# A change to a kernel

A Trainium2 kernel in raw Bass. Each change is traced through the code before it is run; then its result is given, and at the end why.

## The inputs

From the reference program:

~~~python
D_MODEL = 1024
BATCH = 1
SEQ = 256
DEPTH = 1
DEC_BATCH = 1
DEC_SEQ = 512
PAST_LEN = 128
GLA_HEADS = 4
GLA_DK = 64
GLA_DV = 128
GLA_GATE_RANK = 16
GLA_TAU = 16.0
GLA_CHUNK = 64
DIFF_HEADS = 4
DIFF_DH = 64
DIFF_DV = 2 * DIFF_DH
Q_BLOCK = 128
ROPE_THETA = 10000.0
N_EXPERTS = 16
EC_FACTOR = 2
D_EXPERT = 2 * D_MODEL
RMS_EPS = 1e-6
GLA_QK = GLA_HEADS * GLA_DK
GLA_V = GLA_HEADS * GLA_DV
DIFF_QK = DIFF_HEADS * 2 * DIFF_DH
DIFF_V = DIFF_HEADS * DIFF_DV
MIX_WIDTH = GLA_V + DIFF_V
IN_SIZES = (GLA_QK, GLA_QK, GLA_V, GLA_V, GLA_GATE_RANK, GLA_GATE_RANK, DIFF_QK, DIFF_QK, DIFF_V)
IN_WIDTH = sum(IN_SIZES)
kernel_name = "hymba_gla_diffattn_ec_moe_encoder"
_drawn_inputs = setup_inputs
def setup_inputs(seed: int = 0) -> dict:
    key = jax.random.key(seed)
    ks = jax.random.split(key, 24)
    f32 = jnp.float32
    nrm = lambda k, shape, scale: jax.random.normal(k, shape, f32) * scale
    gain = lambda k, n: 1.0 + 0.01 * jax.random.normal(k, (DEPTH, n), f32)
    return {
        "x_prompt": jax.random.normal(ks[0], (BATCH, SEQ, D_MODEL), f32),
        "x_sample": jax.random.normal(ks[1], (DEC_BATCH, DEC_SEQ, D_MODEL), f32),
        "norm1_g": gain(ks[2], D_MODEL),
        "w_in": nrm(ks[3], (DEPTH, D_MODEL, IN_WIDTH), D_MODEL ** -0.5),
        "gla_wg_f": nrm(ks[4], (DEPTH, GLA_GATE_RANK, GLA_QK), GLA_GATE_RANK ** -0.5),
        "gla_bg_f": nrm(ks[5], (DEPTH, GLA_QK), 0.1),
        "gla_wg_b": nrm(ks[6], (DEPTH, GLA_GATE_RANK, GLA_QK), GLA_GATE_RANK ** -0.5),
        "gla_bg_b": nrm(ks[7], (DEPTH, GLA_QK), 0.1),
        "gla_norm_g": gain(ks[8], GLA_DV),
        "qk_norm_q": gain(ks[9], DIFF_DH),
        "qk_norm_k": gain(ks[10], DIFF_DH),
        "lambda_q1": nrm(ks[11], (DEPTH, DIFF_DH), 0.1),
        "lambda_k1": nrm(ks[12], (DEPTH, DIFF_DH), 0.1),
        "lambda_q2": nrm(ks[13], (DEPTH, DIFF_DH), 0.1),
        "lambda_k2": nrm(ks[14], (DEPTH, DIFF_DH), 0.1),
        "diff_norm_g": gain(ks[15], DIFF_DV),
        "w_out": nrm(ks[16], (DEPTH, MIX_WIDTH, D_MODEL), MIX_WIDTH ** -0.5),
        "norm2_g": gain(ks[17], D_MODEL),
        "w_router": nrm(ks[18], (DEPTH, D_MODEL, N_EXPERTS), D_MODEL ** -0.5),
        "w_gate": nrm(ks[19], (DEPTH, N_EXPERTS, D_MODEL, D_EXPERT), D_MODEL ** -0.5),
        "w_up": nrm(ks[20], (DEPTH, N_EXPERTS, D_MODEL, D_EXPERT), D_MODEL ** -0.5),
        "w_down": nrm(ks[21], (DEPTH, N_EXPERTS, D_EXPERT, D_MODEL), D_EXPERT ** -0.5),
    }
def setup_inputs(seed=0):
    import zlib
    import numpy as np
    out = dict(_drawn_inputs(seed))
    spreads = {}
    factors = {'norm1_g': 3.751,
     'gla_bg_f': 3.957,
     'gla_bg_b': 3.818,
     'gla_norm_g': 28.106,
     'qk_norm_q': 5.307,
     'qk_norm_k': 6.133,
     'lambda_k2': 2.758,
     'diff_norm_g': 97.638,
     'norm2_g': 17.052}
    for name, (base, spread) in spreads.items():
        noise = np.random.default_rng([zlib.crc32(name.encode()), seed]).standard_normal(out[name].shape)
        drawn = base * np.exp(spread * noise) if base else spread * noise
        out[name] = __import__('jax').numpy.asarray(drawn.astype(out[name].dtype))
    for name, factor in factors.items():
        out[name] = (out[name] * factor).astype(out[name].dtype)
    return out
~~~

## The kernel

This version passes the check below. Parts that the changes do not touch are left out, as marked.

~~~python
from contextlib import ExitStack
import numpy as np
import concourse.bass as bass
from concourse import mybir
from concourse.alu_op_type import AluOpType as ALU
ACT = mybir.ActivationFunctionType
F32 = mybir.dt.float32
F32R = mybir.dt.float32r
U32 = mybir.dt.uint32
AX_X = mybir.AxisListType.X
P = 128
D = 1024
KD = D // P
T_PROMPT, T_SAMPLE = 256, 512
TOK = T_PROMPT + T_SAMPLE
NT = TOK // P
GROUPS = ((0, 2), (2, 4))
HEADS = 4
DK, DV = 64, 128
# ... lines 20 to 22 left out
SL = 512
C_QK, C_V, C_OG, C_LR = 0, 512, 1024, 1536
C_DQ, C_DK, C_DV = 1568, 2080, 2592
SLICES = (C_QK, C_V, C_DQ, C_OG, C_DK, C_DV)
FIRST = 2
BODY = 4 * NT
ORDER = (2, 3, 4, 5, 0, 1)
POS = {t: p for p, t in enumerate(ORDER)}
FILL = {1: [("unit", 0, 0)], 3: [("unit", 1, 0)],
        5: [("turn", 2, 0)], 6: [("turn", 3, 0)], 7: [("half", 2, 0)], 8: [("half", 3, 0)], 9: [("turn", 4, 0)],
# ... lines 33 to 40 stand in the diff
LAST_BANK = {(0, 0): 4, (0, 1): 5, (1, 0): 6, (1, 1): 1}
EPS = 1e-6
TAU = 16.0
LAM_INIT = 0.2
NE = 16
FE = 2 * D
CAP_P, CAP_S = 2 * T_PROMPT // NE, 2 * T_SAMPLE // NE
CAP = CAP_P + CAP_S
# ... lines 49 to 60 left out
def tile_at(i):
    return ORDER[i % NT] if i >= BODY - NT else i % NT
def roped_at(i):
    h, t = i // NT, i % NT
    v0 = h // 2 * NT
    if h % 2 == 0:
        return {3: (v0,), 4: (v0 + 1,), 5: (v0 + 2,)}.get(t, ())
    return {1: (v0 + 3, v0 + 4), 2: (v0 + 5,)}.get(t, ())
# ... lines 69 to 91 left out
class Chain:
    def __init__(self, eng, sem):
        self.eng, self.sem, self.n, self.base = eng, sem, 0, 0
# ... lines 95 to 99 left out
    def link(self, ins):
        self.mark(ins)
        self.own()
def build(nc, a, y_prompt, y_sample, h2_prompt, h2_sample):
    ctx = ExitStack()
    with ctx:
        def sb(name, shape, dt=F32):
            return ctx.enter_context(nc.sbuf_tensor(name, shape, dt))
        def sem(name):
            return ctx.enter_context(nc.semaphore(name))
        ps = ctx.enter_context(nc.psum_tensor("ps", [P, 8, 512], F32))
# ... lines 111 to 119 left out
        slice_raw = [at(f"slice_raw{j}", 16384 * (j + 1), [P, KD, SL]) for j in range(2)]
# ... lines 121 to 142 left out
        X = at("X", 139264, [P, NT, D])
# ... lines 144 to 173 left out
        ident = at("ident", 220160, [P, P])
# ... lines 175 to 192 left out
        topv = tabf[0:GR, 0:CAP_S]
        topi = tabf[0:GR, 64:64 + CAP_S].bitcast(U32)
        valr = tabf[0:CAP_S, 128:128 + CAP_S]
        idxr = tabf[0:CAP_S, 192:192 + CAP_S]
# ... lines 197 to 202 left out
        cand = at("cand", 211360, [P, 2 * CAP_S])
# ... lines 204 to 209 left out
        s_first, s_const = sem("gain_and_identity_loaded"), sem("constants_loaded")
        s_wrg, s_cand, s_clear, s_wr, s_eps, s_zero = sem("router_scaled"), sem("candidates_ready"), sem("tables_cleared"), sem("router_loaded"), sem("epsilon_written"), sem("states_cleared")
# ... lines 212 to 217 stand in the diff
        s_woh, s_wol = sem("w_out_high_part"), sem("w_out_low_part")
        s_late = sem("late_constants_loaded")
        s_dve, s_act, s_pool = sem("dve_step"), sem("act_step"), sem("pool_step")
# ... lines 221 to 234 left out
        s_s, s_mx, s_p, s_w, s_wt, s_wtc, s_pv, s_pvc = (sem(n) for n in
# ... lines 236 to 243 left out
        s_mt, s_mta, s_mtd, s_op, s_x1 = (sem(n) for n in
            ("mix_turned", "mixT_from_act", "mixT_from_dve", "out_projected", "residual_added"))
        s_rt2, s_hn2, s_tr2, s_h2a, s_h2d = (sem(n) for n in
# ... lines 247 to 250 left out
        s_vals = sem("top_values_listed")
        s_top, s_topT, s_route = sem("top_ready"), sem("top_turned"), sem("routes_ready")
# ... lines 253 to 302 left out
        def turn_bank(t):
            return fill_bank(("dturn", t, 0)) if ("dturn", t, 0) in FILLED else 0
        def diff_bank(t, f):
            x = ("dhalf", t, f)
# ... lines 307 to 317 left out
        def fill_read(x):
            p = POS[x[1]]
            return {"unit": (s_free_a, n_free_a - NT + 1 + p), "turn": (s_mla, p + 1), "dturn": (s_mtd, p + 1), "dhalf": (s_x1, 2 * p + x[2] + 1),
                    "half": (s_xa, HALVES.index(x) + 1 if x in HALVES else 0)}[x[0]]
        ATT = [(g, h, t) for g in (1, 0) for t in range(GROUPS[g][1]) for h in range(HEADS)]
        block = ctx.enter_context(nc.Block())
        @block.sync
        def _(sp):
            def load_rows(t):
                src = a["x_prompt"][0] if t < 2 else a["x_sample"][0]
                r = t if t < 2 else t - 2
                sp.dma_start(X[:, t, :], src[r * P:(r + 1) * P, :]).then_inc(s_x[t], 16)
            def load_slice(n):
                src = a["w_in"][0][:, SLICES[n]:SLICES[n] + SL].rearrange("(k p) n -> p k n", p=P)
# ... lines 332 to 338 stand in the diff
                         .rearrange("(k p) n -> p k n", p=P)).then_inc(s_wlr, 16)
            load_slice(1)
            with nc.allow_non_contiguous_dma(reason="256 gate biases, one a partition and head"):
                sp.dma_start(bg[0:DK, :], a["gla_bg_f"][0].rearrange("(h d) -> d h", d=DK)).then_inc(s_const, 16)
                sp.dma_start(bg[DK:P, :], a["gla_bg_b"][0].rearrange("(h d) -> d h", d=DK)).then_inc(s_const, 16)
            sp.dma_start(tabs[:].rearrange("p a b c -> p (a b c)"), a["rot"]).then_inc(s_const, 16)
            sp.dma_start(scanm[:], a["scan_mask"]).then_inc(s_const, 16)
            sp.dma_start(pmask[:].rearrange("p a b -> p (a b)"), a["pair_mask"]).then_inc(s_const, 16)
            with nc.allow_non_contiguous_dma(reason="two gains a partition"):
                sp.dma_start(ogc[:, 0:1], a["gla_norm_g"].rearrange("o p -> p o")).then_inc(s_const, 16)
                sp.dma_start(ogc[:, 1:2], a["diff_norm_g"].rearrange("o p -> p o")).then_inc(s_const, 16)
            for m, name in enumerate(("lambda_q1", "lambda_k1", "lambda_q2", "lambda_k2")):
                sp.dma_start(lamv[:, m, :], a[name][0:1, :].broadcast_to([P, DK])).then_inc(s_const, 16)
            for m, name in ((0, "qk_norm_q"), (2, "qk_norm_k")):
                sp.dma_start(gains[:, m, :], a[name][0:1, :].broadcast_to([P, DK])).then_inc(s_const, 16)
                for lo, hi in ((0, 32), (32, 0)):
                    sp.dma_start(gains[:, m + 1, lo:lo + 32], a[name][0:1, hi:hi + 32].broadcast_to([P, 32]))\
                        .then_inc(s_const, 16)
            for n in range(2, len(SLICES)):
                sp.wait_ge(s_unit, slice_end(n - 2))
                load_slice(n)
            def load_w_out(f):
                sp.dma_start(slice_raw[f][:], a["w_out"][0][:, f * SL:(f + 1) * SL]
                             .rearrange("(k p) n -> p k n", p=P)).then_inc(s_wout[f], 16)
            sp.wait_ge(s_unit, slice_end(len(SLICES) - 2))
            load_w_out(0)
            for t in ORDER[:4]:
                sp.wait_ge(s_unit, unit_of("tok", len(SLICES) - 1, t) + 1)
                load_rows(t)
            sp.wait_ge(s_unit, len(UNITS))
# ... lines 369 to 371 left out
            sp.dma_start(gnorm2[:], a["norm2_g"][0:1, :].broadcast_to([P, D])).then_inc(s_late, 16)
            sp.wait_ge(s_s, 1)
            sp.dma_start(wr[:], a["w_router"][0].rearrange("(k p) e -> p k e", p=P)).then_inc(s_wr, 16)
            with nc.allow_non_contiguous_dma(reason="1024 gains, eight a partition"):
                sp.dma_start(gcol[:], a["norm2_g"][0].rearrange("(k p) -> p k", p=P)).then_inc(s_wr, 16)
            def load_tile(n):
# ... lines 378 to 381 left out
                src = a[{"g": "w_gate", "u": "w_up", "d": "w_down"}[kind]][0][e, rows, cols]
                sp.dma_start(raw[:, n % RAW, :].rearrange("p (k c) -> p k c", k=2 if kind == "d" else 4),
                             src.rearrange("(k p) c -> p k c", p=P)).then_inc(s_land[n % RAW], 16)
            sp.wait_ge(s_mixa, NT)
            load_tile(5)
            sp.wait_ge(s_s, len(ATT))
            load_tile(6)
            load_tile(7)
            sp.wait_ge(s_pv, len(ATT))
            for n in range(3):
                load_tile(n)
            def store_rows(t):
                dst = y_prompt[0] if t < 2 else y_sample[0]
                r = t if t < 2 else t - 2
                sp.wait_ge(s_x1, 2 * (POS[t] + 1))
                sp.dma_start(dst[r * P:(r + 1) * P, :], X[:, t, :]).then_inc(s_out, 16)
            def store_h2(t):
                p = POS[t]
                sp.wait_ge(s_hn2, p + 1)
                rows = h2_prompt[t * P:(t + 1) * P, :] if t < 2 else h2_sample[(t - 2) * P:(t - 1) * P, :]
                sp.dma_start(rows, hn[:, p % 2, :]).then_inc(s_h2w[p % 2], 16)
# ... lines 403 to 405 left out
            sp.wait_ge(s_mt, NT)
# ... lines 407 to 411 left out
            for n in range(RAW, NTI):
                sp.wait_ge(s_wl, n - RAW + 1)
                load_tile(n)
            sp.wait_ge(s_out, 16 * NT)
            sp.wait_ge(s_add, 32 * NE)
            for b in range(2):
                sp.wait_ge(s_h2w[b], 16 * (NT // 2))
        @block.gpsimd
        def _(pool):
            ch = Chain(pool, s_pool)
# ... lines 422 to 468 left out
            def gather_sample(e):
                pool.indirect_dma_start(out=XE[0:CAP_S, :], out_offset=None, in_=h2_sample,
                                        in_offset=bass.IndirectOffsetOnAxis(ap=sidx[0:CAP_S, e:e + 1], axis=0))\
                    .then_inc(s_gat, 16)
            def gather_prompt(e):
                pool.indirect_dma_start(out=XE[CAP_S:CAP, :], out_offset=None, in_=h2_prompt,
# ... lines 475 to 480 left out
            def add_rows(e):
# ... lines 482 to 486 left out
                pool.indirect_dma_start(out=y_sample[0],
                                        out_offset=bass.IndirectOffsetOnAxis(ap=sidx[0:CAP_S, e:e + 1], axis=0),
                                        in_=Ys[e % 2][0:CAP_S, :], in_offset=None, compute_op=ALU.add)\
# ... lines 490 to 494 left out
            pool.wait_ge(s_clear, 2)
            pool.wait_ge(s_top, CAP_S // 8)
            pool.tensor_copy(valr[0:NE, :], topv[0:NE, :])
            pool.tensor_copy(valr[32:32 + NE, :], topv[32:32 + NE, ::-1]).then_inc(s_vals, 1)
            pool.wait_ge(s_lg, NT)
            pool.memset(XTh[0][:, :, CAP:P].bitcast(F32), 0.0)
            pool.memset(XTl[0][:, :, CAP:P].bitcast(F32), 0.0)
            for j in range(2):
# ... lines 503 to 522 left out
        def _(pe):
            def bank(b):
                return ps[:, b, :]
            def turn_norm(t):
# ... lines 527 to 529 left out
                for k in range(KD):
                    mm = pe.transpose(ps[:, 4 + 2 * (t % 2) + k // 4, (k % 4) * P:(k % 4 + 1) * P],
                                      hn[:, t % 2, k * P:(k + 1) * P], ident[:])
# ... lines 533 to 640 left out
            pe.transpose(ps[:, 2, 0:KD], grow[:], ident[0:KD, 0:KD]).then_inc(s_gt, 1)
# ... lines 642 to 682 left out
            def fill(x):
# ... lines 684 to 688 left out
                if kind == "unit":
                    unit("tok", len(SLICES) - 1, t)
                elif kind == "turn":
                    pe.wait_ge(s_mixa, POS[t] + 1)
                    for k in range(4):
                        mm = pe.transpose(ps[:, bank_, k * P:(k + 1) * P], OA[:, k, t, :], ident[:])
                    mm.then_inc(s_mta_a, 1)
                elif kind == "dturn":
                    diff_turned(t)
                elif kind == "dhalf":
# ... lines 699 to 701 left out
            def gla_half(t, f, bank_, last):
                pe.wait_ge(s_mla, POS[t] + 1)
# ... lines 704 to 709 left out
            def diff_turned(t):
                pe.wait_ge(s_mix, POS[t] + 1)
                for k in range(4):
                    mm = pe.transpose(ps[:, turn_bank(t), k * P:(k + 1) * P], OD[:, t, k * P:(k + 1) * P], ident[:])
                mm.then_inc(s_mt, 1)
            def diff_half(v, f, first=4):
                pe.wait_ge(s_mtd, POS[v] + 1)
                for k in range(4, KD):
                    pe.wait_ge(s_woh, KD * f + k + 1)
                    pe.wait_ge(s_wol, KD * f + k + 1)
# ... lines 720 to 725 stand in the diff
                    t0, n = GROUPS[g]
                    if i >= 2:
                        pe.wait_ge(s_p, 2 * (i - 1))
# ... lines 729 to 734 left out
                if i < len(ATT):
                    for x in FILL.get(i, ()):
                        fill(x)
                if 3 <= i < len(ATT) + 3:
                    v = i - 3
                    n = GROUPS[ATT[v][0]][1]
# ... lines 741 to 744 left out
                        pe.wait_ge(s_wtc, v)
                    for k in range(n):
# ... lines 747 to 752 stand in the diff
                if i >= 4:
                    v = i - 4
                    g, h, t = ATT[v]
# ... lines 756 to 758 left out
                        pe.wait_ge(s_pvc, v)
                    for k in range(n):
# ... lines 761 to 776 stand in the diff
                    pe.wait_ge(s_wrg, 1)
                for k in range(KD):
                    if k % 4 == 0:
                        pe.wait_ge(s_h2d if k else s_h2a, p + 1)
# ... lines 781 to 791 stand in the diff
            router_logits(3)
            rows_turned(5)
            router_logits(4)
            pe.wait_ge(s_pvc, len(ATT))
            gla_half(0, 1, LAST_BANK[0, 1], None)
            router_logits(5)
# ... lines 798 to 801 left out
            for j in range(2):
                mm = pe.transpose(ps[0:GR, 7, (2 + j) * P:(3 + j) * P], afft[:, j].rearrange("p g e -> p (g e)"), ident[:])
            mm.then_inc(s_afT, 1)
            gla_half(1, 1, LAST_BANK[1, 1], None)
            pe.wait_ge(s_mtd, POS[0] + 1)
# ... lines 807 to 809 left out
            diff_half(1, 0, None)
            rows_turned(0)
# ... lines 812 to 822 stand in the diff
            mm.then_inc(s_afT, 1)
            def keep_busy(n):
# ... lines 825 to 831 stand in the diff
                    pe.wait_ge(s_gat, 32 * (e + 1))
                elif e >= 1:
                    pe.wait_ge(s_xtl, 2 * e + 1)
                for k in range(4 * half, 4 * half + 4):
                    mm = pe.transpose(ps[:, rows_bank(e, half), (k % 4) * CAP:(k % 4 + 1) * CAP],
                                      XE[0:CAP, k * P:(k + 1) * P], ident[0:CAP, 0:CAP])
# ... lines 838 to 910 left out
        def _(act):
            ch = Chain(act, s_act)
            act.preload_act_table_set("sqrt_and_others")
            act.dma_start(ident[:], a["ident"]).then_inc(s_first, 16)
            act.dma_start(grow[:], a["norm1_g"][0].rearrange("(k p) -> k p", p=P)).then_inc(s_first, 16)
            def root(out, sums, done):
                act.activation(out, sums, ACT.Sqrt, scale=1.0 / D, bias=eps[:, 0:1]).then_inc(done, 1)
# ... lines 918 to 932 stand in the diff
            def copy_unit(kind, s, t):
                u = unit_of(kind, s, t)
                b = unit_bank(u)
                act.wait_ge(s_unit, u + 1)
                if kind == "qk":
                    t0, n = (0, T_PROMPT) if t == 0 else (T_PROMPT, T_SAMPLE)
                    dst, sc = (Q, DK ** -0.5) if s < 2 else (K, 1.0)
                    for half in range(2):
                        h = 2 * (s % 2) + half
                        src = ps[half * DK:(half + 1) * DK, b, 0:n]
                        act.mul(dst[0:DK, h, t0:t0 + n], src, sc)
                        last = act.mul(dst[DK:P, h, t0:t0 + n], src, sc)
                elif kind == "lr":
                    t0, n = (0, T_PROMPT) if t == 0 else (T_PROMPT, T_SAMPLE)
                    last = act.copy(lrT[:, t0:t0 + n], ps[0:4 * RANK, b, 0:n])
                elif kind == "rope":
# ... lines 949 to 989 left out
            def factors(h):
# ... lines 991 to 993 left out
                ch.mark(act.activation(qtil[:], zT1[:], ACT.Exp, scale=1.0 / TAU))
# ... lines 995 to 1013 left out
            def wout_high_part(f, k):
                act.wait_ge(s_wout[f], 16)
                act.mul(wout_high[f][:, k, :], slice_raw[f][:, k, :], ogc[:, k // 4:k // 4 + 1]).then_inc(s_woh, 1)
            act.wait_ge(s_eps, 1)
            norm_root(0)
            norm_root(1)
# ... lines 1020 to 1028 stand in the diff
            act.wait_ge(s_lrg, 1)
            act.copy(wlrh, wlr[:]).then_inc(s_lrh, 1)
            for c in range(4):
                norm_turned(c + 2)
                copy_unit("qk", c, 0)
            copy_unit("lr", 0, 0)
            for c in range(4):
                if c == 3:
                    high_parts(1)
# ... lines 1038 to 1041 left out
            for t in range(NT):
                if t == NT - 1:
                    high_parts(2)
# ... lines 1045 to 1050 left out
            for i in range(BODY):
                h, t = i // NT, i % NT
                turning = t == NT - 1 and h + 1 < HEADS
                if turning:
                    high_parts(FIRST + h + 1)
# ... lines 1056 to 1093 left out
            def diff_root(t):
                act.wait_ge(s_pvc, 4 * (POS[t] + 1))
                ch.link(act.activation(roots[:, t, 4:8], hsums[:, t, 4:8], ACT.Ln, scale=1.0 / DV, bias=eps[:, 0:1]))
                act.activation(roots[:, t, 4:8], roots[:, t, 4:8], ACT.Exp, scale=-0.5).then_inc(s_rtd, 1)
            def diff_high(t):
                act.wait_ge(s_mt, POS[t] + 1)
# ... lines 1100 to 1102 left out
            def gla_turned(t):
                x = ("turn", t, 0)
                act.wait_ge(s_mta_a, POS[t] + 1)
                act.copy(MTh[:, :, t * P:(t + 1) * P], ps[:, fill_bank(x), :].rearrange("p (k c) -> p k c", k=4))\
                    .then_inc(s_mha, 1)
            for i in range(len(ATT) + 4):
                if i < len(ATT):
# ... lines 1110 to 1114 left out
                    for m in range(2):
                        act.activation(prob[i % 3][:, m, 0:n], ps[:, 2 * (i % 2) + m, 0:n], ACT.Exp,
                                       bias=st[:, 56 + 2 * (i % 2) + m:57 + 2 * (i % 2) + m],
                                       accum_out=st[:, 60 + 2 * (i % 2) + m:61 + 2 * (i % 2) + m]).then_inc(s_p, 1)
# ... lines 1119 to 1126 left out
                if 3 <= i < len(ATT) + 3:
                    v = i - 3
                    n = GROUPS[ATT[v][0]][1]
# ... lines 1130 to 1134 left out
                if i >= 4:
                    v = i - 4
                    g, h, t = ATT[v]
# ... lines 1138 to 1142 left out
                for x in FILL.get(i, ()):
                    if x[0] == "dturn":
                        diff_high(x[1])
                if i - 1 in (1, 3):
                    copy_unit("tok", len(SLICES) - 1, ORDER[4] if i == 2 else ORDER[5])
                if i == 0:
                    gla_roots()
                for x in FILL.get(i + 1, ()):
                    if x[0] == "turn":
                        gla_turned(x[1])
                for k in HALF_LOWS.get(i + 1, ()):
# ... lines 1154 to 1160 stand in the diff
            def rows_root(v):
# ... lines 1162 to 1168 stand in the diff
            def h2_copied(v, f):
                p = POS[v]
                act.wait_ge(s_tr2, 2 * p + f + 1)
                if p >= 2:
                    act.wait_ge(s_lg, p - 1)
                act.copy(h2T[p % 2][:, 4 * f:4 * f + 4, :], ps[:, 2 + f, :].rearrange("p (k c) -> p k c", k=4))\
                    .then_inc(s_h2d if f else s_h2a, 1)
# ... lines 1176 to 1193 stand in the diff
                if n >= CONV:
                    act.wait_ge(s_used, n - CONV + 1)
# ... lines 1196 to 1200 left out
            def gated(e):
# ... lines 1202 to 1204 left out
                for half in range(2):
                    c = slice(half * 512, (half + 1) * 512)
                    act.mul(Ys[e % 2][0:CAP_S, c], ps[0:CAP_S, 4 + half, :], gate[0:CAP_S, e:e + 1])
                    act.mul(Yp[e % 2][0:CAP_P, c], ps[CAP_S:CAP, 4 + half, :], gate[CAP_S:CAP, e:e + 1])\
# ... lines 1209 to 1236 left out
            act.mul(Ys[e % 2][0:CAP_S, 0:512], ps[0:CAP_S, 4, :], gate[0:CAP_S, e:e + 1])
            act.mul(Yp[e % 2][0:CAP_P, 0:512], ps[CAP_S:CAP, 4, :], gate[CAP_S:CAP, e:e + 1]).then_inc(s_y, 1)
            act.wait_ge(*tile_used("d", NQ - 1))
            act.mul(Yp[e % 2][0:CAP_P, 512:D], ps[CAP_S:CAP, 5, :], gate[CAP_S:CAP, e:e + 1]).then_inc(s_y, 1)
        @block.vector
        def _(dve):
            ch = Chain(dve, s_dve)
            def low_parts(n, steps=range(KD)):
                for k in steps:
                    dve.wait_ge(s_wih, KD * n + k + 1)
                    dve.scalar_tensor_tensor(slice_low[n % 2][:, k, :], slice_raw[n % 2][:, k, :], gcol1[:, k:k + 1],
                                             wih[:, k, :].bitcast(F32), ALU.mult, ALU.subtract).then_inc(s_wil, 1)
            def normed(t):
                dve.wait_ge(s_rt1, t + 1)
                ch.link(dve.reciprocal(st[:, 16 + t:17 + t], st[:, 16 + t:17 + t]))
                if t >= 2:
# ... lines 1253 to 1260 stand in the diff
                                      HTh[:, 4 * f:4 * f + 4, t * P:(t + 1) * P].bitcast(F32),
                                      ALU.subtract).then_inc(s_ht_d, 1)
# ... lines 1263 to 1274 left out
            def sums(h):
                dve.wait_ge(s_sp, h + 1)
                dve.wait_ge(s_zb, 2 * h + 2)
                ch.link(dve.tensor_tensor(zT2[:], zT1[:], zT2[:], ALU.subtract))
# ... lines 1279 to 1301 left out
            def mask(h, g):
# ... lines 1303 to 1306 left out
                for d in range(2):
                    src = ps[:, (6 if g == 0 else 4) + d, 0:n * P]
# ... lines 1309 to 1338 left out
            def inverse_roots(v):
# ... lines 1340 to 1342 left out
                ch.link(dve.scalar_tensor_tensor(work, sums, DK * EPS, root, ALU.add, ALU.mult))
                ch.link(dve.scalar_tensor_tensor(work, work, -0.5 / DK, root, ALU.mult, ALU.mult))
# ... lines 1345 to 1355 left out
            def gla_squares(h):
                dve.wait_ge(s_oc, 2 * (h + 1))
                ch.link(dve.tensor_tensor(squareA[:], OA[:, h].rearrange("p t c -> p (t c)"),
# ... lines 1359 to 1362 left out
            def wout_low_part(f, k):
                dve.wait_ge(s_woh, KD * f + k + 1)
                dve.scalar_tensor_tensor(wout_low[f][:, k, :], slice_raw[f][:, k, :], ogc[:, k // 4:k // 4 + 1],
                                         wout_high[f][:, k, :].bitcast(F32), ALU.mult, ALU.subtract)\
# ... lines 1367 to 1375 stand in the diff
            dve.tensor_tensor(wlr[:], wlr[:], gcol1.unsqueeze(2).broadcast_to([P, KD, 2 * RANK]), ALU.mult)\
                .then_inc(s_lrg, 1)
            norm_low(2)
            normed(4)
            norm_low(3)
            normed(5)
            norm_low(4)
            dve.wait_ge(s_lrh, 1)
            dve.tensor_tensor(wlrl, wlr[:], wlrh.bitcast(F32), ALU.subtract).then_inc(s_lrl, 1)
            norm_low(5)
            low_parts(1)
# ... lines 1387 to 1393 left out
            ch.mark(dve.tensor_tensor_reduce(lamv[:, 0, :], lamv[:, 0, :], lamv[:, 1, :], 1.0, 0.0,
# ... lines 1395 to 1399 left out
            ch.link(dve.tensor_tensor(nlam[:, 0:1], nlam[:, 3:4], nlam[:, 2:3], ALU.subtract))
            ch.mark(dve.tensor_scalar(nlam[:, 0:1], nlam[:, 0:1], -LAM_INIT, None, ALU.add))
# ... lines 1402 to 1465 left out
            def gla_turned_low(t):
                dve.wait_ge(s_mha, POS[t] + 1)
                dve.tensor_tensor(MTl[:, t, :, :], ps[:, fill_bank(("turn", t, 0)), :]
                                  .rearrange("p (k c) -> p k c", k=4),
                                  MTh[:, :, t * P:(t + 1) * P].bitcast(F32), ALU.subtract).then_inc(s_mla, 1)
            def gla_half_added(x):
# ... lines 1472 to 1474 left out
                dst = X[:, t, f * 512:(f + 1) * 512]
                dve.tensor_tensor(dst, dst, ps[:, fill_bank(x), :], ALU.add).then_inc(s_xa, 1)
            def diff_mixed(t):
                dve.wait_ge(s_rtd, POS[t] + 1)
# ... lines 1479 to 1482 left out
            def diff_low(t):
                dve.wait_ge(s_mta, POS[t] + 1)
                dve.tensor_tensor(MTl[:, t, :, :], ps[:, turn_bank(t), :].rearrange("p (k c) -> p k c", k=4),
                                  MTh[:, :, t * P:(t + 1) * P].bitcast(F32), ALU.subtract).then_inc(s_mtd, 1)
            def diff_half_added(v, f):
                dve.wait_ge(s_op, 2 * POS[v] + f + 1)
                dve.wait_ge(s_x[v], 32)
                x = X[:, v, f * 512:(f + 1) * 512]
                dve.tensor_tensor(x, x, ps[:, diff_bank(v, f), :], ALU.add).then_inc(s_x1, 1)
            def beside(i):
# ... lines 1493 to 1495 left out
                for x in FILL.get(i + 2, ()):
                    if x[0] == "turn":
                        gla_mixed(x[1])
                for x in FILL.get(i, ()):
                    if x[0] == "turn":
# ... lines 1501 to 1508 stand in the diff
                for k in HALF_LOWS.get(i, ()):
# ... lines 1510 to 1514 left out
                if i >= 10 and (i - 10) % 4 == 0:
                    diff_mixed(ORDER[(i - 10) // 4])
            for i in range(len(ATT) + 2):
                if i < len(ATT):
                    n = GROUPS[ATT[i][0]][1] * P
                    b = 2 * (i % 2)
                    dve.wait_ge(s_s, i + 1)
                    if i >= 2:
                        dve.wait_ge(s_p, 2 * (i - 1))
                    dve.tensor_reduce(st[:, 56 + b:58 + b], ps[:, b:b + 2, 0:n], AX_X, ALU.max, negate=True)\
                        .then_inc(s_mx, 1)
                if 1 <= i <= len(ATT):
                    v = i - 1
                    b = 2 * (v % 2)
                    dve.wait_ge(s_p, 2 * v + 2)
                    if v >= 2:
                        dve.wait_ge(s_w, v - 1)
                    ch.link(dve.reciprocal(st[:, 160 + b:162 + b], st[:, 60 + b:62 + b]))
                    dve.tensor_tensor(st[:, 164 + b:165 + b], st[:, 161 + b:162 + b], nlam[:, 0:1],
                                      ALU.mult).then_inc(s_c, 1)
                if i >= 2:
                    v = i - 2
                    n = GROUPS[ATT[v][0]][1] * P
# ... lines 1538 to 1544 left out
            def rows_normed(v):
# ... lines 1546 to 1554 left out
                dve.scalar_tensor_tensor(hn[:, p % 2, :], X[:, v, :], r, gnorm2[:],
                                         ALU.mult, ALU.mult).then_inc(s_hn2, 1)
            def root_refined(v):
                dve.wait_ge(s_rt2, POS[v] + 1)
# ... lines 1559 to 1561 left out
            def h2_copied(v):
                p = POS[v]
                dve.wait_ge(s_tr2, 2 * p + 2)
                if p >= 2:
                    dve.wait_ge(s_lg, p - 1)
                dve.tensor_copy(h2T[p % 2][:, 4:8, :], ps[:, 3, :].rearrange("p (k c) -> p k c", k=4)).then_inc(s_h2d, 1)
# ... lines 1568 to 1570 left out
            def affinity_shifted(part, lg, root, stat, n):
                shape = list(part.shape)
                ch.link(dve.tensor_tensor(part, lg, root.broadcast_to(shape), ALU.mult))
                ch.link(dve.tensor_reduce(stat, part, AX_X, ALU.max))
                dve.tensor_tensor(part, part, stat.unsqueeze(len(shape) - 1).broadcast_to(shape), ALU.subtract)\
                    .then_inc(s_lmx, 1)
            def affinity_scaled(part, stat, n):
                shape = list(part.shape)
                dve.wait_ge(s_lex, n)
                ch.link(dve.tensor_reduce(stat, part, AX_X, ALU.add))
# ... lines 1581 to 1590 stand in the diff
            rows_normed(3)
            h2_copied(5)
# ... lines 1593 to 1601 left out
            def top_eight(rows, c, values, n, more):
                dve.max(topv[rows, c:c + 8], values).then_inc(s_top, 1)
                dve.wait_ge(s_top, n)
                ch.link(dve.max_index(topi[rows, c:c + 8], topv[rows, c:c + 8], values))
                if more:
                    ch.link(dve.match_replace(aff[rows, :], topv[rows, c:c + 8], values, -1.0))
            both = slice(0, CAP_S)
            dve.wait_ge(s_afT, 1)
            for c in range(0, CAP_S, 8):
                top_eight(both, c, ps[both, 7, 2 * P:4 * P] if c == 0 else aff[both, :], c // 8 + 1, c + 8 < CAP_S)
                if c == 8:
                    diff_low(1)
                elif c == 16:
                    diff_half_added(0, 0)
                elif c == 24:
                    diff_half_added(0, 1)
                elif c == 32:
                    root_refined(0)
                    rows_normed(0)
                elif c == 40:
# ... lines 1622 to 1627 stand in the diff
            prompt = afft[:, :, 2, 0:NE]
            dve.wait_ge(s_lg, NT)
            affinity_shifted(prompt, logit[:, :, 2, 0:NE], root_of[:, :, 2].unsqueeze(2), stat_of[:, :, 2], 2)
            rows_normed(1)
            affinity_scaled(prompt, stat_of[:, :, 2], 2)
            first, second = slice(0, NE), slice(32, 32 + NE)
            val, idx = cand[:, 0:CAP_S], cand[:, CAP_S:2 * CAP_S]
            n = CAP_S
            dve.wait_ge(s_topT, 1)
            ch.link(dve.tensor_copy(cand[0:n, :], ps[0:n, 7, 2 * P:3 * P]))
            ch.mark(dve.tensor_tensor(take[0:n, :], val[0:n, first], val[0:n, second], ALU.is_ge))
            ch.link(dve.scalar_tensor_tensor(shift[0:n, :], idx[0:n, first], -float(2 * P), idx[0:n, second],
                                             ALU.add, ALU.subtract))
            ch.link(dve.tensor_tensor(shift[0:n, :], shift[0:n, :], take[0:n, :], ALU.mult))
            dve.scalar_tensor_tensor(sidx[0:n, :], idx[0:n, second], float(2 * P), shift[0:n, :],
                                     ALU.add, ALU.add).then_inc(s_route, 1)
            ch.mark(dve.tensor_tensor(gate[0:n, 0:NE], val[0:n, first], val[0:n, second], ALU.max))
            rest = slice(CAP_S, GR)
            dve.wait_ge(s_afT, 2)
            for c in range(0, CAP_P, 8):
                top_eight(rest, c, ps[rest, 2, 0:2 * P] if c == 0 else aff[rest, :], CAP_S // 8 + c // 8 + 1, c + 8 < CAP_P)
# ... lines 1649 to 1726 left out
~~~

## The check

Each version is built for the chip and then run in the instruction-level simulator with its race detector on. The run must end, and the outputs must be finite and agree with the reference within bounds. A version can fail by a data race, a semaphore race, a deadlock, NaN or inf, wrong values, a read of memory that it has not written, or a refusal by the build. The simulator fills memory that was never written with NaN and refuses most reads of bytes that still belong to an earlier tile.

## Change 1, to the kernel above

~~~diff
--- before.py
+++ after.py
@@ -33,8 +33,8 @@
         10: [("turn", 5, 0)], 11: [("half", 4, 0)], 12: [("half", 2, 1)], 13: [("half", 3, 1), ("dturn", 2, 0)],
         14: [("half", 5, 0)], 15: [("half", 4, 1)], 16: [("half", 5, 1)], 17: [("dturn", 3, 0), ("dhalf", 2, 0)],
         18: [("dhalf", 2, 1)], 19: [("dturn", 4, 0), ("dhalf", 3, 0)], 20: [("dhalf", 3, 1)], 21: [("dhalf", 4, 0)],
-        22: [("dhalf", 4, 1)], 23: [("turn", 0, 0), ("dturn", 5, 0)], 24: [("turn", 1, 0)], 25: [("dhalf", 5, 0)],
-        26: [("dhalf", 5, 1)]}
+        22: [("dhalf", 4, 1), ("turn", 0, 0)], 23: [("dturn", 5, 0)], 24: [("dhalf", 5, 0)], 25: [("dhalf", 5, 1)],
+        26: [("turn", 1, 0)]}
 STEP = {x: i for i, xs in FILL.items() for x in xs}
 HALF_LOWS = {8: (0,), 9: (1,), 10: (2,), 11: (3,), 12: (4,), 13: (5,), 14: (6,), 15: (7,)}
 LAST_HALVES = ((0, 0), (0, 1), (1, 0), (1, 1))
@@ -212,6 +212,7 @@
         s_gt, s_gcol, s_lrg = sem("norm1_gains_turned"), sem("norm1_gains_copied"), sem("lowrank_weights_scaled")
         s_wlr, s_wg = sem("lowrank_weights_loaded"), sem("gate_weights_loaded")
         s_win = [sem(f"projection_slice_loaded{i}") for i in range(2)]
+        s_win0 = [sem(f"first_slice_part_loaded{i}") for i in range(KD // 2)]
         s_wih, s_wil = sem("slice_high_part"), sem("slice_low_part")
         s_lrh, s_lrl = sem("lowrank_high_part"), sem("lowrank_low_part")
         s_wout = [sem(f"w_out_half_loaded{i}") for i in range(2)]
@@ -332,7 +333,9 @@
                 sp.dma_start(slice_raw[n % 2][:], src).then_inc(s_win[n % 2], 16)
             load_rows(0)
             load_rows(1)
-            load_slice(0)
+            for j in range(KD // 2):
+                src = a["w_in"][0][2 * j * P:2 * (j + 1) * P, SLICES[0]:SLICES[0] + SL].rearrange("(k p) n -> p k n", p=P)
+                sp.dma_start(slice_raw[0][:, 2 * j:2 * j + 2, :], src).then_inc(s_win0[j], 16)
             for t in range(2, NT):
                 load_rows(t)
             sp.dma_start(wlr[:], a["w_in"][0][:, C_LR:C_LR + 2 * RANK]
@@ -720,6 +723,18 @@
                     mm = three(ps[:, diff_bank(v, f), :], MTh[:, k - 4, v * P:(v + 1) * P], MTl[:, v, k - 4, :],
                                wout_high[f][:, k, :], wout_low[f][:, k, :], k, first, KD - 1)
                 mm.then_inc(s_op, 1)
+            def rows_turned(v):
+                p = POS[v]
+                if p == 0:
+                    pe.wait_ge(s_p, 2 * len(ATT))
+                for f in range(2):
+                    pe.wait_ge(s_x1, 2 * p + f + 1)
+                    if p >= 1:
+                        pe.wait_ge(s_h2d if f else s_h2a, p)
+                    for k in range(4):
+                        mm = pe.transpose(ps[:, 2 + f, k * P:(k + 1) * P],
+                                          X[:, v, (4 * f + k) * P:(4 * f + k + 1) * P], ident[:])
+                    mm.then_inc(s_tr2, 1)
             for i in range(len(ATT) + 4):
                 if i < len(ATT):
                     g, h, t = ATT[i]
@@ -747,6 +762,8 @@
                         mm = pe.transpose(ps[:, 4, k * P:(k + 1) * P],
                                           wmix[v % 2][:, k * P:(k + 1) * P], ident[:])
                     mm.then_inc(s_wt, 1)
+                if i == len(ATT) + 3:
+                    rows_turned(2)
                 if i >= len(ATT):
                     for x in FILL.get(i, ()):
                         fill(x)
@@ -761,16 +778,6 @@
                         mm = pe.matmul(ps[:, 5, 0:DV], wT[v % 2][:, k, :],
                                        VD[:, t0 + k, h * DV:(h + 1) * DV], start=(k == 0), stop=(k == n - 1))
                     mm.then_inc(s_pv, 1)
-            def rows_turned(v):
-                p = POS[v]
-                for f in range(2):
-                    pe.wait_ge(s_x1, 2 * p + f + 1)
-                    if p >= 1:
-                        pe.wait_ge(s_h2d if f else s_h2a, p)
-                    for k in range(4):
-                        mm = pe.transpose(ps[:, 2 + f, k * P:(k + 1) * P],
-                                          X[:, v, (4 * f + k) * P:(4 * f + k + 1) * P], ident[:])
-                    mm.then_inc(s_tr2, 1)
             def router_logits(v):
                 c, p = logit_column(v), POS[v]
                 if p == 0:
@@ -781,11 +788,9 @@
                     mm = pe.matmul(ps[:, 7, c:c + NE], h2T[p % 2][:, k, :], wr[:, k, :],
                                    start=(k == 0), stop=(k == KD - 1))
                 mm.then_inc(s_lg, 1)
-            pe.wait_ge(s_p, 2 * len(ATT))
-            rows_turned(2)
-            rows_turned(3)
             pe.wait_ge(s_wtc, len(ATT))
             gla_half(0, 0, LAST_BANK[0, 0], None)
+            rows_turned(3)
             pe.wait_ge(*fill_read(last_in_bank(7)))
             router_logits(2)
             rows_turned(4)
@@ -812,11 +817,11 @@
             router_logits(0)
             diff_half(1, 1, None)
             rows_turned(1)
+            router_logits(1)
             pe.wait_ge(s_vals, 1)
             pe.transpose(ps[0:CAP_S, 7, 2 * P:2 * P + CAP_S], valr, ident[0:CAP_S, 0:CAP_S])
             pe.wait_ge(s_cand, 1)
             pe.transpose(ps[0:CAP_S, 7, 2 * P + CAP_S:3 * P], idxr, ident[0:CAP_S, 0:CAP_S]).then_inc(s_topT, 1)
-            router_logits(1)
             pe.wait_ge(s_aff, 2)
             for j in range(2):
                 mm = pe.transpose(ps[0:GR, 2, j * P:(j + 1) * P], afft[:, j].rearrange("p g e -> p (g e)"), ident[:])
@@ -825,7 +830,7 @@
                 for _ in range(n):
                     pe.matmul(ps[:, 0, :], wh[:, 0, 0:P], wh[:, 0, 0:512], start=True, stop=True)
             pe.wait_ge(s_wh, 1)
-            keep_busy(46)
+            keep_busy(34)
             pe.wait_ge(s_tables, 1)
             def turn_rows(e, half):
                 if half == 0:
@@ -918,15 +923,18 @@
             def high_parts(n, steps=range(KD)):
                 if n >= 1:
                     act.wait_ge(s_unit, slice_end(n - 1))
-                act.wait_ge(s_win[n % 2], 16 * (n // 2 + 1))
+                if n >= 1:
+                    act.wait_ge(s_win[n % 2], 16 * (n // 2 + n % 2))
                 for k in steps:
+                    if n == 0:
+                        act.wait_ge(s_win0[k // 2], 16)
                     act.mul(wih[:, k, :], slice_raw[n % 2][:, k, :], gcol1[:, k:k + 1]).then_inc(s_wih, 1)
             def norm_root(t):
                 act.wait_ge(s_x[t], 16)
                 ch.link(act.activation(junk1[:], X[:, t, :], ACT.Square, accum_out=st[:, t:t + 1]))
                 root(st[:, 16 + t:17 + t], st[:, t:t + 1], s_rt1)
-            def norm_turned(t):
-                for f in range(2):
+            def norm_turned(t, halves=(0, 1)):
+                for f in halves:
                     act.wait_ge(s_tr1, 2 * t + f + 1)
                     act.copy(HTh[:, 4 * f:4 * f + 4, t * P:(t + 1) * P],
                              ps[:, 4 + 2 * (t % 2) + f, :].rearrange("p (k c) -> p k c", k=4)).then_inc(s_ht_a, 1)
@@ -1020,9 +1028,14 @@
             act.wait_ge(s_gt, 1)
             act.copy(gcol1, ps[:, 2, 0:KD]).then_inc(s_gcol, 1)
             act.wait_ge(s_gcol, 1)
-            norm_turned(0)
-            norm_turned(1)
-            high_parts(0)
+            high_parts(0, (0,))
+            norm_turned(0, (0,))
+            norm_turned(0, (1,))
+            high_parts(0, (1,))
+            norm_turned(1, (0,))
+            high_parts(0, (2,))
+            norm_turned(1, (1,))
+            high_parts(0, range(3, KD))
             for t in range(2, NT):
                 norm_root(t)
             act.preload_act_table_set("natural_log_exp_and_others")
@@ -1154,7 +1167,6 @@
                     wout_high_part(1, k)
                 if i >= 8 and i % 4 == 0:
                     diff_root(ORDER[(i - 8) // 4])
-            diff_root(ORDER[NT - 1])
             def rows_squared(v):
                 act.wait_ge(s_x1, 2 * (POS[v] + 1))
                 ch.link(act.activation(junk[:], X[:, v, :], ACT.Square, accum_out=st[:, v:v + 1]))
@@ -1162,7 +1174,6 @@
                 rows_squared(v)
                 root(st[:, 16 + v:17 + v], st[:, v:v + 1], s_rt2)
             def rows_inverse_root(v):
-                rows_squared(v)
                 r = st[:, 32 + root_place(v):33 + root_place(v)]
                 ch.link(act.activation(r, st[:, v:v + 1], ACT.Ln, scale=1.0 / D, bias=eps[:, 0:1]))
                 act.activation(r, r, ACT.Exp, scale=-0.5).then_inc(s_rt2, 1)
@@ -1176,18 +1187,24 @@
             def affinity_exp(part, n):
                 act.wait_ge(s_lmx, n)
                 act.activation(part, part, ACT.Exp).then_inc(s_lex, 1)
+            h2_copied(2, 0)
+            diff_root(ORDER[NT - 1])
             act.preload_act_table_set("sqrt_and_others")
-            for v in ORDER[:4]:
+            rows_root(2)
+            for v in ORDER[1:4]:
                 h2_copied(v, 0)
                 rows_root(v)
             act.preload_act_table_set("natural_log_exp_and_others")
             diff_high(0)
             affinity_exp(afft[:, :, 0:2, 0:NE], 1)
             diff_high(1)
-            for v in ORDER[4:]:
-                rows_inverse_root(v)
-                h2_copied(v, 0)
-                h2_copied(v, 1)
+            rows_squared(0)
+            h2_copied(0, 0)
+            h2_copied(0, 1)
+            rows_inverse_root(0)
+            rows_squared(1)
+            h2_copied(1, 0)
+            rows_inverse_root(1)
             affinity_exp(afft[:, :, 2, 0:NE], 2)
             def split(n):
                 act.wait_ge(s_land[n % RAW], 16 * (n // RAW + 1))
@@ -1253,8 +1270,8 @@
                     dve.wait_ge(s_tr1, 2 * (t - 1))
                 dve.tensor_scalar(hn[:, t % 2, :], X[:, t, :], st[:, 16 + t:17 + t], None, ALU.mult)\
                     .then_inc(s_hn1, 1)
-            def norm_low(t):
-                for f in range(2):
+            def norm_low(t, halves=(0, 1)):
+                for f in halves:
                     dve.wait_ge(s_ht_a, 2 * t + f + 1)
                     dve.tensor_tensor(HTl[:, t, 4 * f:4 * f + 4, :],
                                       ps[:, 4 + 2 * (t % 2) + f, :].rearrange("p (k c) -> p k c", k=4),
@@ -1367,9 +1384,13 @@
                     .then_inc(s_wol, 1)
             normed(0)
             normed(1)
+            low_parts(0, (0,))
             norm_low(0)
-            norm_low(1)
-            low_parts(0)
+            low_parts(0, (1,))
+            norm_low(1, (0,))
+            low_parts(0, (2,))
+            norm_low(1, (1,))
+            low_parts(0, range(3, KD))
             normed(2)
             normed(3)
             dve.wait_ge(s_wlr, 16)
@@ -1501,8 +1522,7 @@
                         gla_turned_low(x[1])
                     elif x[0] == "half":
                         gla_half_added(x)
-                for x in FILL.get(i - 1, ()):
-                    if x[0] == "dturn":
+                    elif x[0] == "dturn":
                         diff_low(x[1])
                     elif x[0] == "dhalf":
                         diff_half_added(x[1], x[2])
@@ -1581,10 +1601,9 @@
                 ch.link(dve.reciprocal(stat, stat))
                 dve.tensor_tensor(part, part, stat.unsqueeze(len(shape) - 1).broadcast_to(shape), ALU.mult)\
                     .then_inc(s_aff, 1)
+            h2_copied(2)
+            gla_turned_low(1)
             diff_mixed(0)
-            diff_half_added(5, 0)
-            h2_copied(2)
-            diff_half_added(5, 1)
             h2_copied(3)
             rows_normed(2)
             h2_copied(4)
@@ -1622,6 +1641,7 @@
                     diff_half_added(1, 0)
                 elif c == 48:
                     diff_half_added(1, 1)
+            h2_copied(1)
             ch.mark(dve.tensor_copy(idxr[0:NE, :], topi[0:NE, :]))
             dve.tensor_copy(idxr[32:32 + NE, :], topi[32:32 + NE, ::-1]).then_inc(s_cand, 1)
             root_refined(1)
~~~

### Trace

1. Hunks in order.
 - FILL: turn 0 moves from step 23 to 22, turn 1 from 24 to 26, dhalf 5 from 25 and 26 to 24 and 25.
 - `s_win0`: four new semaphores. Slice 0 loads in four two-k parts into `slice_raw[0]`.
 - PE: `rows_turned` is defined earlier and takes in the `s_p` wait. `rows_turned(2)` (banks 2, 3) runs at i = 27, and `rows_turned(3)` follows `gla_half(0, 0)`.
 - PE: `router_logits(1)` (bank 7) moves ahead of the `valr` and `idxr` transposes (bank 7). `keep_busy` drops to 34.
 - ACT: `high_parts` counts, interleaved halves, `diff_root(1)` later, `rows_squared` split out, `h2_copied(1, 1)` dropped.
 - DVE: interleaved low parts, dturn and dhalf handled at `FILL.get(i)`, `gla_turned_low(1)` after the loop, `h2_copied(1)` added.

2. Slice loading: do the counts still match? `s_win[0]` now receives only n = 2 and n = 4. The wait `16 * (n // 2 + n % 2)` gives 16 for n = 1, 16 for 2, 32 for 3, 32 for 4 and 48 for 5. `s_win[1]` receives n = 1, 3, 5, so 16, 32, 48 agree. For n = 0, k = 0, 1 wait `s_win0[0]`, and k = 6, 7 wait `s_win0[3]`, each with its own 16. The source [256, 512] becomes [128, 2, 512], which is the shape of the destination slice.

3. Interleaving at the start: is there a cycle? ACT runs part 0, halves (0,0) and (0,1), part 1, half (1,0), part 2, half (1,1), then parts 3 to 7. DVE waits `s_wih` 1, `s_ht_a` 1 and 2, `s_wih` 2, `s_ht_a` 3, `s_wih` 3, `s_ht_a` 4, which is the same order. `normed(0)` and `normed(1)` still come first on DVE, so PE can raise `s_tr1` for both tiles. The gain wait `s_gcol` precedes the first part. Nothing circular appears.

4. FILL timing, with `len(ATT)` = 24.
 - dturn 2 at 13: `diff_mixed(2)` runs at DVE step 10. PE turns at 13, ACT runs `diff_high(2)` at 13, and DVE runs `diff_low(2)` at 13. PE's step 13 transpose uses v = 10, whose mix DVE made at step 12.
 - Step 22: turn 0 needs `s_mixa` 5 from DVE step 20 (`FILL.get(i + 2)`). ACT takes it at the end of step 21, when exp 21 is already issued, so DVE's `s_p` 44 at step 22 is met.
 - Step 23 to 24: dhalf (5,0) needs `s_mtd` 4 from DVE step 23, which needs ACT step 23 and PE step 23.
 - Steps 24 and 25: DVE adds dhalf 5 when `s_op` reaches 7 and 8. The loop runs to i = 25, so the removed explicit adds are replaced, provided the unseen call to `beside` covers 25.
 - Step 26: turn 1 needs `s_mixa` 6 from DVE step 24. ACT copies it at the end of step 25. PE step 26 needs `s_w` 24 from DVE step 25 and wT copies that ACT has already made. DVE finishes it with `gla_turned_low(1)` after the loop.
 The bank choice of `fill_bank` is left out, but each previous reader is from an earlier or the same step in this order. No deadlock shows.

5. `rows_turned(2)` at i = 27: banks 2 and 3 were last read by the exps, and `s_p` 48 covers them. `s_x1` 2 came at step 18. DVE can now write `h2T[0][:, 4:8]` while PE's last PV product still reads `wT` and `VD`. The address of `h2T` is left out, so no overlap can be shown. ACT's half follows `s_pv` 24. `rows_turned(3)` waits `s_h2a` 1 and `s_h2d` 1, both raised without needing it. This remains only an open point.

6. ACT tail: does holding `rows_inverse_root(0)` behind the h2 copies block DVE? DVE waits for it in `root_refined(0)` at c = 32. ACT first needs `s_tr2` 9 and 10, and PE's `rows_turned(0)` needs `s_x1` 9 and 10, raised at c = 16 and c = 24. `diff_half(1, 0)` before it needs `s_mtd` 6, from c = 8. That closes without a cycle. `rows_squared` is called once for each of tiles 0 and 1.

7. The `s_h2d` count: DVE raises 1 to 4 for tiles 2 to 5, ACT raises 5 for tile 0, and DVE raises 6 for tile 1. DVE's sixth waits `s_tr2` 12, and PE reaches that only after `pe.wait_ge(s_h2d if f else s_h2a, p)` with p = 5. The two incrementing engines are therefore ordered.
 `h2_copied(1)` precedes `s_cand`, while PE's `rows_turned(1)` and `router_logits(1)` need nothing after it. No deadlock arises there either.

8. Bank 7 after the move: who reads it when? PE now runs `router_logits(1)`, whose last matmul raises `s_lg` to 6. It then waits `s_vals` and writes `ps[0:CAP_S, 7, 2 * P:2 * P + CAP_S]`, waits `s_cand`, and writes `ps[0:CAP_S, 7, 2 * P + CAP_S:3 * P]`.
 DVE raises `s_cand` with the `idxr` copy, runs `root_refined(1)`, then
 `dve.wait_ge(s_lg, NT)` and `affinity_shifted(prompt, logit[:, :, 2, 0:NE], ...)`.
 The logits were written by `mm = pe.matmul(ps[:, 7, c:c + NE], ...)`. The definition of `logit` is left out, but no printed line copies them out of PSUM, and its first use takes `tensor_tensor(part, lg, root...)` straight after the `s_lg` wait. On that reading DVE reads bank 7, partitions 0 to 127.

9. Is anything ordering that read against the two transposes? Before the change both transposes preceded `router_logits(1)` on PE. PE matmuls complete in program order, so `s_lg` 6 covered them. Now they come after the increment. DVE's `dve.wait_ge(s_topT, 1)` stands after `affinity_scaled`, too late. PE's waits are `s_vals` (Pool, after `s_top` 8) and `s_cand` (DVE, before the read), and neither follows the read.
 DVE's start and PE's writes are both released around `s_lg` 6, so overlap is likely. The columns differ, but partitions 0 to 63 cover two shared quadrants. The Trainium skill's PSUM page says a TensorE write and a VectorE access to one bank and quadrant collide even at disjoint columns, and asks for guarding by bank.

10. Elsewhere: the earlier logits and the top tables stay ordered through `s_aff` and `s_x1`. The Pool memset of `XTh` also waits `s_lg` NT, which no longer covers the `valr` and `idxr` transposes. Its address is unseen. `keep_busy(34)` only shortens filler.

11. Weighing: waits and counts close, and no deadlock appears. The fault met first is the unordered use of bank 7 in step 9, which rests on `logit` being the PSUM view. The forecast is a data race reported as a bank conflict between PE's top-table transposes and DVE's read of the prompt logits. The possible `h2T` and `XTh` overlaps rank below it.

Verdict before the run: it fails with a data race (chance of passing: 23 in 100).

### Result

The version failed with a data race.

~~~text
PsumBankConflict: PSUM bank conflict (core 0): DVE READ(ps) and the earlier PE WRITE(ps) both use PSUM bank 7, partitions 0-31, and nothing orders them: the earlier instruction is PE instruction #1885 and engine DVE is only synchronized with PE instructions through #1883.
Prior Instruction I-3862 :  PE Matmult wait:S[candidates_ready]>=1 out=[dt.float32@ps_set+3904:[[4096, 64], [1, 64]]] in=[dt.float32@ident_114_set:[[128, 64], [1, 64]], dt.float32@tabf_137_set+192:[[384, 64], [1, 64]]] start_tensor_calc=True stop_tensor_calc=True is_transpose=True tile_size=(64, 64) tile_position=(0, 0)  update:S[top_turned]++1
Current Instruction I-13308 : DVE TensorTensor wait:S[router_logits]>=6 out=[dt.float32@afft_138_set+64:[[192, 128], [96, 2], [1, 16]]] in=[dt.float32@ps_set+3648:[[4096, 128], [96, 2], [1, 16]], dt.float32@st_116_set+34:[[192, 128], [3, 2], [0, 16]]] op=AluOpType.mult  update:S[dve_step]++1
~~~

## Trying a fix

Step 9 found this. PE #1885 is the `idxr` transpose that raises `s_topT`; DVE I-13308 is the prompt logits read in `affinity_shifted`, ordered only through #1883 by `s_lg` 6. A repair must make that read follow both transposes; moving the `s_topT` wait keeps `router_logits(1)` early.

~~~diff
--- before.py
+++ after.py
@@ -1648,4 +1648,5 @@
             prompt = afft[:, :, 2, 0:NE]
             dve.wait_ge(s_lg, NT)
+            dve.wait_ge(s_topT, 1)
             affinity_shifted(prompt, logit[:, :, 2, 0:NE], root_of[:, :, 2].unsqueeze(2), stat_of[:, :, 2], 2)
             rows_normed(1)
@@ -1654,5 +1655,4 @@
             val, idx = cand[:, 0:CAP_S], cand[:, CAP_S:2 * CAP_S]
             n = CAP_S
-            dve.wait_ge(s_topT, 1)
             ch.link(dve.tensor_copy(cand[0:n, :], ps[0:n, 7, 2 * P:3 * P]))
             ch.mark(dve.tensor_tensor(take[0:n, :], val[0:n, first], val[0:n, second], ALU.is_ge))
~~~

`s_topT` 1 comes from the second transpose, and PE matmuls complete in order, so both bank 7 writes precede the DVE read. `s_cand` and the last `s_top` increment that Pool's `s_vals` needs come earlier on DVE, so no cycle forms, and the `cand` copy stays covered. The main risk is Pool's `XTh` memset, which `s_lg` no longer places after the transposes; an overlap with `valr` or `idxr` is unlikely, so a pass is expected. Chance of passing: 83 in 100.

The patched version failed with a data race.

~~~text
RaceCondition: Serialization hazard (Pool instruction with Q7 core 0 writing SBUF partitions 32-47 then Pool instruction with Q7 core 2 writing SBUF partitions 32-47): the earlier instruction is Pool instruction #51 and engine Pool is only synchronized with Pool instructions through #49 when the current instruction issues; two Q7 cores both reading, or both writing, the same 16 SBUF partitions at the same time can corrupt data and hang the Pool engine (seen on trn2 hardware). Make the Pool engine wait for the earlier instruction's completion before it issues the current one.
Earlier instruction:
I-1079 :  PL TensorCopy out=[dt.float32@tabf_137_set+12416:[[384, 16], [1, 64]]] in=[dt.float32@tabf_137_set+12351:[[384, 16], [-1, 64]]]  update:S[top_values_listed]++1
Current instruction:
[cut]
~~~

### A second try, on top of the first

The bank 7 conflict no longer shows; the first patch fell short on Pool, where a hazard hidden by it appears. Pool #51 is the reversed `topv[32:32 + NE, ::-1]` copy into `valr`: its operand starts at partition 32, so core 0 writes 32-47. The current instruction is cut; likely it is the first `XTh[0]` memset, where core 2 writes 32-47. Before the change, `pool.wait_ge(s_lg, NT)` followed the copy through PE's `s_vals` wait ahead of `router_logits(1)`. Moving `router_logits(1)` first removed that link, leaving Pool synchronized through #49. Pool must wait for #51 before the memsets. `s_vals` would cover the copy alone; `s_topT`, raised after PE's `s_vals` and `s_cand` waits, also restores the memsets' old place after both transposes.

~~~diff
--- before.py
+++ after.py
@@ -501,4 +501,5 @@
             pool.tensor_copy(valr[32:32 + NE, :], topv[32:32 + NE, ::-1]).then_inc(s_vals, 1)
             pool.wait_ge(s_lg, NT)
+            pool.wait_ge(s_topT, 1)
             pool.memset(XTh[0][:, :, CAP:P].bitcast(F32), 0.0)
             pool.memset(XTl[0][:, :, CAP:P].bitcast(F32), 0.0)
~~~

PE raises `s_topT` only after waiting `s_vals` 1, which #51 posts on completion, so the memsets follow the copy and both transposes, as they did before the change. No cycle forms: `s_vals` is posted earlier on Pool and `s_cand` needs nothing from the memsets. Both users of the final `s_lg` count shown outside PE are now covered. A later fault in left-out lines could still surface, but the old order is restored, so a pass is likely. Chance of passing: 88 in 100.

The patched version passed the check.

The run confirms that nothing unordered is left for the check to report; it does not show that Pool needed all of `s_topT`, and the patched version was not run on a chip. Both faults are cured, with more order than the second needs: `s_vals` would cover the `valr` copy. What is given up is overlap: on DVE `affinity_shifted`, `rows_normed(1)` and `affinity_scaled`, and on Pool the memsets, again start after both transposes, as they did before the change. `router_logits(1)` stays early on PE, but no printed user of `s_lg` 6 outside PE now starts ahead of the transposes.

The first try's "must" is too strict: transposes that wait for the read would order that pair as well. The second message cuts its current instruction, so that it is a memset is inferred from the core number, the order of the code and the passing patch; the definition of `XTh` is left out.

## Why change 1 failed

A wait on `s_lg` covers what PE issued up to that increment and what PE had waited for by then, and nothing later. Before the change both transposes, and through PE's `s_vals` wait the Pool copy as well, stood ahead of `router_logits(1)`; `s_lg` 6 protected them without naming them.

Two rules decide the case. The Trainium skill's PSUM page asks for engines to be ordered by bank and quadrant, not by address. Its GPSIMD page says that consecutive Pool instructions are no barrier between Q7 cores. The cores are counted from the operand's start partition, so a copy that starts at partition 32 and a memset over all partitions put different cores on partitions 32-47. Pool then has to wait for its own copy's completion.

A chip can be harmed: the Trainium skill measured TensorE-write against VectorE-read collisions at disjoint columns, with error 1004 and mostly wrong data in the reads. The hazard of two cores on the same partitions is real on trn2. This kernel on a chip: not run.

The trace in hindsight. Step 9 decided the first fault: "neither follows the read". Step 8 rested on the left-out definition of `logit`; the first message's read of `ps` confirms that it views PSUM bank 7.

Step 10 came near the second fault. It saw that the `XTh` memset's `s_lg` wait no longer covers the `valr` and `idxr` transposes, but it asked only about addresses and missed that the same wait had covered Pool's own `valr` copy. Step 11 likewise ranks a possible `XTh` overlap and leaves out the lost order between the two Pool instructions. The first try's forecast made the same slip: it named the memset but feared an overlap of bytes.

Step 4 rested on the unseen `fill_bank` and call to `beside`, and step 5 left `h2T` open because its address is not printed. The patched version keeps that `h2T` order, and its run reported no fault there. Its Pool wait puts the memsets after both transposes, so the run does not tell whether `XTh` overlaps what they read.

To carry over. When an engine's work moves past an instruction whose semaphore is awaited elsewhere, list what that wait used to cover, also through the first engine's own waits, for every engine that awaits it.
